# A change to a kernel

A Trainium2 kernel in raw Bass. Each change is traced through the code before it is run; then its result is given, and at the end why.

## The inputs

From the reference program:

~~~python
D_MODEL = 1024
BATCH = 1
SEQ = 512
DEPTH = 2
DEC_BATCH = 8
DEC_SEQ = 16
PAST_LEN = 256
CHUNK = 64
Q_BLOCK = 128
EPS = 1e-6
FOX_HEADS = 6
FOX_DIM = 64
FOX_W = FOX_HEADS * FOX_DIM
DSA_HEADS = 4
DSA_DIM = 64
DSA_W = DSA_HEADS * DSA_DIM
IDX_HEADS = 8
IDX_DIM = 32
TOPK_MAX = 256
MLA_HEADS = 6
MLA_Q_LORA = 256
MLA_KV_LORA = 128
MLA_NOPE = 64
MLA_ROPE = 32
MLA_V = 64
MLA_W = MLA_HEADS * MLA_V
ROPE_THETA = 10000.0
REL_BUCKETS = 32
REL_MAX_DIST = 128
D_FF = -(-8 * D_MODEL // (3 * 256)) * 256
IN_SPLITS = (FOX_W, FOX_W, FOX_W, FOX_HEADS,
             DSA_W, DSA_DIM, DSA_DIM, IDX_HEADS * IDX_DIM, IDX_DIM, IDX_HEADS,
             MLA_Q_LORA, MLA_KV_LORA, MLA_ROPE)
D_IN = sum(IN_SPLITS)
kernel_name = 'hybrid_streaming_encoder_step'
~~~

The reference program's inputs, by name, type and shape:

~~~text
x_prompt: float32 [1, 512, 1024]
x_sample: float32 [8, 16, 1024]
cache_fox_k: float32 [2, 8, 256, 6, 64]
cache_fox_v: float32 [2, 8, 256, 6, 64]
cache_fox_logf: float32 [2, 8, 256, 6]
cache_dsa_k: float32 [2, 8, 256, 64]
cache_dsa_v: float32 [2, 8, 256, 64]
cache_idx_k: float32 [2, 8, 256, 32]
cache_mla_ckv: float32 [2, 8, 256, 128]
cache_mla_kpe: float32 [2, 8, 256, 32]
rel_bias: float32 [32, 4]
norm_mix: float32 [2, 1024]
w_in: float32 [2, 1024, 2254]
fox_gq: float32 [2, 64]
fox_gk: float32 [2, 64]
fox_bf: float32 [2, 6]
dsa_gq: float32 [2, 64]
dsa_gk: float32 [2, 64]
idx_gk: float32 [2, 32]
mla_gqa: float32 [2, 256]
mla_wqb: float32 [2, 256, 576]
mla_gqn: float32 [2, 64]
mla_gqr: float32 [2, 32]
mla_gkv: float32 [2, 128]
mla_gkr: float32 [2, 32]
mla_wkvb: float32 [2, 128, 768]
mla_gkn: float32 [2, 64]
w_fox_out: float32 [2, 384, 1024]
w_dsa_out: float32 [2, 256, 1024]
w_mla_out: float32 [2, 384, 1024]
w_gate: float32 [2, 1024, 3072]
w_o: float32 [2, 1024, 1024]
norm_ffn: float32 [2, 1024]
w_ffn_in: float32 [2, 1024, 5632]
w_ffn_out: float32 [2, 2816, 1024]
~~~

## The kernel

This version passes the check below. Parts that the changes do not touch are left out, as marked.

~~~python
from contextlib import ExitStack
import concourse.bass as bass
from concourse import mybir
F32 = mybir.dt.float32
F32R = mybir.dt.float32r
BF16 = mybir.dt.bfloat16
ALU = mybir.AluOpType
ACT = mybir.ActivationFunctionType
AX = mybir.AxisListType
P = 128
D, DEPTH, SEQ, DECB, DECT, PAST = 1024, 2, 512, 8, 16, 256
FH, DH, MH, IH = 6, 4, 6, 8
HD, IDM, ROPE = 64, 32, 32
QL, KVL = 256, 128
DFF = 2816
TT = (SEQ + DECB * DECT) // P
# ... lines 17 to 68 left out
for _n, _w in (("ident", P), ("ones", P), ("tri", P), ("btri", P), ("suffix", P), ("fchunk", P), ("fdec", P), ("delta", DECT), ("bsel", DECB), ("cos", TT * ROPE),
# ... lines 70 to 75 left out
for _n, _w in (("eye", P), ("causal", P), ("chunk", P), ("mfox", 240), ("mall", 240), ("rsel", DECB * HD), ("gsel", FH * P), ("fsel", 4 * FH * DECT)):
# ... lines 77 to 81 left out
for _n, _w in (("gqa", QL), ("gkv", KVL), ("gkr", ROPE), ("gqr", ROPE), ("fgk", HD), ("dgk", HD),
               ("igk", IDM), ("fbf", FH)):
# ... lines 84 to 86 left out
FOX_ITEMS = [("fox", 2 * p + e, t) for p in range(FH // 2) for t in range(PT_TILES) for e in range(2)] + [("foxs", None, b) for b in range(DECB)]
MLA_ITEMS = [("mla", 2 * p + e, t) for p in range(MH // 2) for t in range(PT_TILES) for e in range(2)] + [("mlas", None, b) for b in range(DECB)]
DSA_ITEMS = [("dsa", h, t) for t in range(PT_TILES) for h in range(DH)] + [("dsas", None, b) for b in range(DECB)]
I_FOX, I_MLA, I_DSA = 0, len(FOX_ITEMS), len(FOX_ITEMS) + len(MLA_ITEMS)
ALL_ITEMS = FOX_ITEMS + MLA_ITEMS + DSA_ITEMS
N_ITEMS = len(ALL_ITEMS)
I_FOXS, I_MLAS, I_DSAS = I_MLA - DECB, I_DSA - DECB, N_ITEMS - DECB
# ... lines 94 to 96 left out
SIDE = [[] for _ in range(N_ITEMS + 6)]
for _b in range(DECB):
    SIDE[I_FOXS + 5 + _b].append(("foxs_out", _b))
# ... lines 100 to 103 left out
    SIDE[I_FOXS - 2 + _b].append(("foxs", _b))
    SIDE[I_DSAS - 2 + _b].append(("dsas_keys", _b))
for _t in range(TT):
    SIDE[I_FOXS + 2 + _t].append(("mla_turn", _t))
    SIDE[I_FOXS + 1 + _t].append(("mla_norm", _t))
    SIDE[I_FOXS + _t].append(("mla_expand", _t))
    SIDE[I_FOXS - 1 + _t].append(("mla_latent", _t))
# ... lines 111 to 117 left out
_ORDER = ("index_sum", "foxs_out", "mlas_out", "dsas_out", "mla_streams", "mla_turn", "mla_absorb", "mla_norm", "mlas_norm", "mla_expand", "mlas_keys", "mla_latent",
# ... lines 119 to 121 left out
_JOBS_OF = {"foxs_out": 1, "mlas_out": 1, "dsas_out": 1, "mla_streams": 1, "mla_turn": 4, "mla_absorb": 2, "mla_expand": 4, "mlas_keys": 2, "mla_latent": 1,
            "index": 1}
JOB, JOBS = {}, 0
DSA_ORDER = [TT - 1] + list(range(PT_TILES))
for _part, _jobs in ([(("dsa", _t), 2) for _t in DSA_ORDER] + [(("gate_sums", 0), 2), (("gate_past", 0), 1), (("weights", 0), 1)]
                     + [_part for _b in range(DECB) for _part in
                        [(("fox", _b - 2), 2)] * (0 <= _b - 2 < TT)]
                     + [(_p, 3 if _p == ("mla_expand", TT - 1) else _JOBS_OF[_p[0]]) for _side in SIDE for _p in _side if _p[0] in _JOBS_OF]):
    JOB[_part] = JOBS
# ... lines 131 to 136 left out
for _n, _item in enumerate(ALL_ITEMS):
    _sum += GATE_WEIGHT[_item[0]]
    while (len(GATE_AT) + 1 - GATE_FIRST) * _total <= (GATE_HALVES - GATE_FIRST) * _sum:
        GATE_AT.append(_n - _n % 2 if _n < I_FOXS else _n + 1 - _n % 2 if I_MLA <= _n < I_MLAS - 4
# ... lines 141 to 148 left out
HOME = {
# ... lines 150 to 152 left out
    "zd": 14848, "logf": 15232, "qzr": 15360, "at_dsa": 15360, "qf": 16256, "kn_mla": 16256, "qn_mla": 17792,
    "qrope": 19328, "ropet": 22400, "onehot": 22912, "gst": 23936, "bkrep": 26496, "at_fox": 26496, "ikrep": 29056,
    "masks_f32": 25472, "sq_a": 34176, "sq_b": 36480, "v_dsa": 38016, "kpe": 39296, "kt": 39936, "xt13": 39936,
    "gnorm": 40960, "g1": 40960, "ff_act": 45056, "act": 47616, "kf": 47616, "g3": 48640, "rope_new": 52224,
    "qzm": 52736, "wz": 53760, "ktb0": 53760, "rope_past1": 55040, "ctb1": 57088, "g6": 56320, "p_d": 57856, "mv": 60032, "g7": 64000,
    "qt": 66176, "relu": 66176, "g4": 71680, "p_i": 71904, "wkv": 78464, "g2": 79360, "wqb": 81536,
# ... lines 159 to 165 stand in the diff
for _part, _w in ([(("dsa", _t), 6) for _t in range(TT)] + [(("fox", _t), 12) for _t in range(TT)]
                  + [(("latent", _t), 3) for _t in range(TT)]
                  + [(_p, {"mla_expand": 18, "mlas_keys": 12}[_p[0]]) for _side in SIDE for _p in _side
                     if _p[0] in ("mla_expand", "mlas_keys")]):
    ROOT[_part] = len(ROOT_WIDTHS)
    ROOT_WIDTHS.append(_w)
RSLOT = 4
class Signal:
    def __init__(self, sem, per_layer=0, credit=0):
        self.sem, self.per_layer, self.credit = sem, per_layer, credit
    def at(self, layer, n):
        return layer * self.per_layer + (self.credit + n)
def build_program(nc, io):
    ctx = ExitStack()
    with ctx:
        def sig(name, per_layer=0, credit=0):
            return Signal(ctx.enter_context(nc.semaphore(name)), per_layer, credit)
# ... lines 183 to 201 left out
        def home(name, shape, dt=F32, of=None, off=0):
            at = r_pool + HOME[of or name] + off
            width = 2 if dt == BF16 else 4
            for n in shape[1:]:
                width *= n
            assert at + width <= nc.sbuf_usable_end, name
            return place(name, shape, at, dt)
# ... lines 209 to 218 left out
        wx_lo = [home("wx_lo0", [P, 1024], F32R, "sx", 4096), home("wx_lo1", [P, 1024], F32R, "sums")]
# ... lines 220 to 231 left out
        w8 = place("w8", [P, DECB], r_w8)
        top8 = place("top8", [P, 8], r_w8 + 32)
        x_sb = home("x_sb", [P, TT, D])
# ... lines 235 to 248 left out
        w_sums = home("w_sums", [P, SUMS, 512], F32, "sums")
# ... lines 250 to 258 left out
        p_v = home("p_v", [P, TT, 390])
# ... lines 260 to 264 left out
        wkv = home("wkv", [P, MH, 2 * HD])
        probs = home("probs", [P, 3, 512])
        probs_t = home("probs_t", [P, 4, 512])
# ... lines 268 to 272 left out
        qf, kf = (home(n, [P, FH // 2, SEQ]) for n in ("qf", "kf"))
# ... lines 274 to 276 left out
        logf = home("logf", [P, TT, FH])
        lf_t = home("lf_t", [P, 4, TT, FH], F32, "logf", 128)
        qn_fox, kn_fox = (home(n, [P, FH // 2, P]) for n in ("qn_fox", "kn_fox"))
        qz = home("qz", [P, 2, FH // 2, 96])
        ktb = [home(f"ktb{k}", [P, FH // 2, PAST], F32, f"ktb{k // 2}", 3072 * (k % 2)) for k in range(4)]
        lf_past = home("lf_past", [P, 2, 2, 120])
        cum_past = home("cum_past", [120, 2 * PAST])
# ... lines 284 to 290 stand in the diff
        qa = home("qa", [P, 2, MH, MD])
        ka = home("ka", [P, 2, MH, MD])
        qa_new = home("qa_new", [P, MH * MD], F32, "qa", 2304)
        ka_new = home("ka_new", [P, MH * HD], F32, "ka", 2304)
        qt, kt = (home(n, [MD, FH, SEQ]) for n in ("qt", "kt"))
        mv = home("mv", [P, PT_TILES, MH, HD])
        av = home("av", [P, 2, P])
        olt = home("olt", [P, MH, P])
        ckv_new = home("ckv_new", [P, KVL])
        qn_mla, kn_mla = (home(n, [P, FH // 2, P]) for n in ("qn_mla", "kn_mla"))
        qrope = home("qrope", [ROPE, MH, P])
        rope_new = home("rope_new", [ROPE, P])
        rope_past = [home(f"rope_past{k}", [ROPE, PAST], F32, f"rope_past{k // 2}", 1024 * (k % 2)) for k in range(4)]
        ckvc = home("ckvc", [P, DECB, 2, KVL])
        lat_scores = home("lat_scores", [P, 3, 2, MH * DECT])
        wkt, q_lat = home("wkt", [P, MH // 2, KVL]), home("q_lat", [P, MH, P])
        ctb = [home(f"ctb{k}", [P, PAST], F32, f"ctb{k // 2}", 1024 * (k % 2)) for k in range(4)]
        qzm = home("qzm", [P, 2, MH // 2, 96])
# ... lines 309 to 315 left out
        pen = home("pen", [P, 1152])
        sdec = home("sdec", [P, PAD + PAST + P])
        iktb = home("iktb", [P, 2, PAST])
        relus = home("relus", [P, 4, PAST + P])
        wz = home("wz", [P, DECB, P])
# ... lines 321 to 325 left out
        dv_past = home("dv_past", [P, DECB, 2, HD])
        ktbd = [home(f"ktbd{k}", [P, DECB // 2, PAST]) for k in range(2)]
# ... lines 328 to 336 left out
        def pen_of(t, a, b):
            return pen[:, PEN_AT[t] + a:PEN_AT[t] + b]
# ... lines 339 to 366 left out
        it_scores, it_max, it_exp, it_sum, it_tr, it_pt, it_pv, it_out = (
            sig(n, N_ITEMS) for n in ("it_scores", "it_max", "it_exp", "it_sum", "it_tr", "it_pt", "it_pv", "it_out"))
        it_norm = sig("it_norm", NORMED[-1])
        tp_done, tp_out = sig("tp_done", JOBS), sig("tp_out", JOBS)
        dsa_ready, fox_ready, latent_ready = (sig(n, TT) for n in ("dsa_ready", "fox_ready", "latent_ready"))
# ... lines 372 to 378 stand in the diff
        dv_in, ktbd_in = sig("dv_in", 16), [sig(f"ktbd_in{k}", 16) for k in range(2)]
        qz_ready, qzm_ready, zd_ready = (sig(n, DECB) for n in ("qz_ready", "qzm_ready", "zd_ready"))
        zi_ready, weights_ready, wz_ready = sig("zi_ready", 1), sig("weights_ready", 1), sig("wz_ready", 1)
        ix_done, ix_relu, ix_dec = (sig(n, DECB) for n in ("ix_done", "ix_relu", "ix_dec"))
        ix_used, sdec_made = sig("ix_used", len(IX_JOBS)), sig("sdec_made", 1)
        pen_ready, bias_in = sig("pen_ready", PT_TILES), sig("bias_in", 16 * 3 * DH)
        store_fox, store_mla, store_dsa = sig("store_fox", 3 * STORED), sig("store_mla", 2 * STORED), sig("store_dsa", 3 * STORED)
        dve_tick, pe_tick, pool_tick, sp_tick = (sig(n) for n in ("dve_tick", "pe_tick", "pool_tick", "sp_tick"))
# ... lines 387 to 428 left out
        block = ctx.enter_context(nc.Block())
        def own_wait(eng, tick):
            eng.sem_inc(tick.sem, 1)
        @block.sync
        def _(sp):
# ... lines 434 to 438 left out
            sp.dma_start(x_sb[:, 0, :], x_rows[0]).then_inc(x0_in[0].sem, 16)
            sp.dma_start(consts[:, 0:P], io["consts"][:, 0:P]).then_inc(ident_in.sem, 16)
            sp.dma_start(x_sb[:, 1, :], x_rows[1]).then_inc(x0_in[1].sem, 16)
            for L in range(DEPTH):
                def chunk(c, slot, width=1024, layer=L):
                    sp.wait_ge(lo_made.sem, lo_made.at(layer, c - 1))
                    own_wait(sp, sp_tick)
# ... lines 446 to 449 left out
                if L == 0:
                    chunk(0, 0, 2 * GROUPS[0][1])
                    chunk(1, 1, 2 * GROUPS[0][1])
                    sp.dma_start(x_sb[:, 2, :], x_rows[2]).then_inc(x0_in[2].sem, 16)
                    for t in range(3, TT):
                        sp.dma_start(x_sb[:, t, :], x_rows[t]).then_inc(x0_in[t].sem, 16)
                    sp.dma_start(consts[:, P:NCONST], io["consts"][:, P:NCONST]).then_inc(const_in.sem, 16)
                def past(name, b):
                    return io["cache_" + name][L, b].rearrange("(j p) n -> p j n", p=P)
                def all_past(name):
                    return io["cache_" + name][L].rearrange("b (j p) n -> p b j n", p=P)
                for c in range(4 if L else 2, C_GATE):
# ... lines 462 to 465 left out
                    if c == 8:
                        sp.wait_ge(w_used.sem, w_used.at(L, 2))
                        own_wait(sp, sp_tick)
                        sp.dma_start(lf_past[:, :, :, :], io["cache_fox_logf"][L]).then_inc(lf_in.sem, 16)
# ... lines 470 to 472 left out
                    if c == 4:
                        if L == 0:
                            sp.wait_ge(tab_early.sem, 1)
                            own_wait(sp, sp_tick)
                            sp.wait_ge(tab_late.sem, 1)
                            own_wait(sp, sp_tick)
                            sp.dma_start(io["bias_rows"].rearrange("h p n -> p h n"), bvec[:, :, :]).then_inc(tab_saved.sem, 16)
                            sp.wait_ge(masks_made.sem, 1)
                            own_wait(sp, sp_tick)
                        sp.wait_ge(y_out.sem, y_out.at(L, 0))
                        own_wait(sp, sp_tick)
                        sp.dma_start(iktb[:, :, :], io["cache_idx_kt"][L]).then_inc(iktb_in.sem, 16)
# ... lines 485 to 487 left out
                own_wait(sp, sp_tick)
# ... lines 489 to 493 left out
                own_wait(sp, sp_tick)
                sp.wait_ge(lf_log.sem, lf_log.at(L, 3))
                own_wait(sp, sp_tick)
                for t in range(TT):
                    k = p_qk[:, t, FH * HD:2 * FH * HD].rearrange("p (h d) -> p h d", d=HD)
                    sp.dma_start(out_rows("fox_k", L, t), k).then_inc(store_fox.sem, 16)
                    sp.dma_start(out_rows("fox_v", L, t), p_v[:, t, 0:FH * HD].rearrange("p (h d) -> p h d", d=HD)).then_inc(store_fox.sem, 16)
                    sp.dma_start(out_rows("fox_logf", L, t), logf[:, t, :]).then_inc(store_fox.sem, 16)
                def gate_store(k):
                    m, half = divmod(k, 2)
                    sp.wait_ge(g_moved.sem, g_moved.at(L, k + 1))
                    own_wait(sp, sp_tick)
# ... lines 506 to 512 left out
                sp.wait_ge(latent_ready.sem, latent_ready.at(L, TT))
                own_wait(sp, sp_tick)
                for t in range(TT):
                    sp.dma_start(out_rows("mla_ckv", L, t), p_m[:, t, QL:QL + KVL]).then_inc(store_mla.sem, 16)
                    sp.dma_start(out_rows("mla_kpe", L, t), kpe[:, t, :]).then_inc(store_mla.sem, 16)
                def fox_keys(b):
# ... lines 519 to 525 stand in the diff
                    sp.dma_start(rope_past[b % 4][:, :], io["cache_mla_kpet"][L, :, b, :]).then_inc(rope_in[b % 4].sem, 16)
                def bias_tables():
                    rows = io["bias_rows"]
                    for h in range(DH):
                        at = lambda off, ap: bass.AP(tensor=rows.tensor, offset=h * P * NTOK + off, ap=ap)
                        sp.dma_start(bias[:, h, :], at(P - 1, [[NTOK - 1, P], [1, 512]])).then_inc(bias_in.sem, 16)
                        r = slice(h * DECT, (h + 1) * DECT)
                        sp.dma_start(biasd[r, 0:PAST], at(PAST - 1, [[NTOK - 1, DECT], [1, PAST]])).then_inc(bias_in.sem, 16)
                        sp.dma_start(biasd[r, PAST:PAST + P].rearrange("p (b t) -> p b t", t=DECT),
                                     at(SEQ - 1, [[NTOK - 1, DECT], [0, DECB], [1, DECT]])).then_inc(bias_in.sem, 16)
                def gates_back(n):
                    sp.dma_start(graw[n][:, :, :], io["gates"][n]).then_inc(g_in.sem, 16)
                for step in range(N_ITEMS + 2):
# ... lines 539 to 541 left out
                    if step == 6:
                        sp.wait_ge(store_dsa.sem, store_dsa.at(L, STORED * 3))
                        own_wait(sp, sp_tick)
                        sp.wait_ge(store_fox.sem, store_fox.at(L, STORED * 3))
                        own_wait(sp, sp_tick)
                        sp.wait_ge(store_mla.sem, store_mla.at(L, STORED * 2))
                        own_wait(sp, sp_tick)
                        sp.wait_ge(it_scores.sem, it_scores.at(L, 6))
                        own_wait(sp, sp_tick)
                        for b in range(4):
                            fox_keys(b)
                    if step == 12:
                        sp.wait_ge(it_max.sem, it_max.at(L, 12))
                        own_wait(sp, sp_tick)
                        for b in range(2):
                            fox_values(b)
                    b = step - (I_FOXS - 2)
                    if 4 <= b < DECB:
# ... lines 560 to 568 stand in the diff
                        sp.wait_ge(it_max.sem, it_max.at(L, 39))
                        own_wait(sp, sp_tick)
                        for b in range(4):
                            latents(b)
                            rope_keys(b)
                        sp.dma_start(wkt[:, :, :], io["mla_wkvbt"][L]).then_inc(wkt_in.sem, 16)
                        sp.dma_start(ckvc[:, :, :, :], all_past("mla_ckv")).then_inc(ckvc_in.sem, 16)
                    b = step - (I_MLAS - 5)
                    if 4 <= b < DECB:
                        sp.wait_ge(tp_done.sem, tp_done.at(L, JOB["mlas_keys", b - 4] + 2))
                        own_wait(sp, sp_tick)
                        latents(b)
                    b = step - (I_MLAS - 2)
                    if 4 <= b < DECB:
                        sp.wait_ge(it_scores.sem, it_scores.at(L, I_MLAS + b - 3))
                        own_wait(sp, sp_tick)
                        rope_keys(b)
                    if step == 47:
                        sp.wait_ge(it_max.sem, it_max.at(L, 46))
                        own_wait(sp, sp_tick)
                        bias_tables()
                    if step == 71:
                        sp.wait_ge(it_max.sem, it_max.at(L, 70))
                        own_wait(sp, sp_tick)
                        sp.wait_ge(it_out.sem, it_out.at(L, 64))
                        own_wait(sp, sp_tick)
                        sp.dma_start(ktbd[0][:, :, :], io["cache_dsa_kt"][L, :, 0:4, :]).then_inc(ktbd_in[0].sem, 16)
                        sp.dma_start(dv_past[:, :, :, :], all_past("dsa_v")).then_inc(dv_in.sem, 16)
                    if step == 73:
                        sp.wait_ge(tp_out.sem, tp_out.at(L, JOB["mla_streams", 0] + 1))
                        own_wait(sp, sp_tick)
                        sp.dma_start(ktbd[1][:, :, :], io["cache_dsa_kt"][L, :, 4:8, :]).then_inc(ktbd_in[1].sem, 16)
                    if step == 73:
                        for half in range(2):
                            sp.wait_ge(g_out[half].sem, g_out[half].at(L, 16 * 3 * GATE_KEPT))
                            own_wait(sp, sp_tick)
                    if step in (73, 75, 77, 78, 79, 80):
                        sp.wait_ge(it_max.sem, it_max.at(L, step - 1))
                        own_wait(sp, sp_tick)
# ... lines 608 to 614 left out
                for n in range(KD - 2):
                    chunk(C_OUTS + 4 + n, n % 2)
                    if n == 1:
                        sp.wait_ge(y_used.sem, y_used.at(L, 9))
                        own_wait(sp, sp_tick)
                        if L:
                            sp.wait_ge(y_out.sem, y_out.at(L, 0))
                            own_wait(sp, sp_tick)
                    if n >= 1:
                        sp.dma_start(x_sb[:, n - 1, :], (y_rows if L else x_rows)[n - 1]).then_inc(x_in.sem, 16)
                sp.wait_ge(mix_ready.sem, mix_ready.at(L, KD))
                own_wait(sp, sp_tick)
# ... lines 627 to 629 left out
                def ff_chunk(c):
                    before = c - 4 if c >= C_FF + 6 else c - 2
                    if c < C_FF + 4 or c >= C_FF + 6:
                        sp.wait_ge(lo_made.sem, lo_made.at(L, MADE[before]))
                        own_wait(sp, sp_tick)
                    else:
                        sp.wait_ge(ln_tr.sem, ln_tr.at(L, 4 * TT))
                        own_wait(sp, sp_tick)
                    if before - before % 2 in FAST:
                        sp.wait_ge(sums_made.sem, sums_made.at(L, SUMS * (FAST.index(before - before % 2) + 1)))
                        own_wait(sp, sp_tick)
# ... lines 641 to 644 left out
                own_wait(sp, sp_tick)
# ... lines 646 to 650 left out
                for t in range(TT):
                    if L == DEPTH - 1 and t == TT - 1:
                        sp.wait_ge(x_added.sem, x_added.at(L, 7 * TT))
                        own_wait(sp, sp_tick)
                        sp.dma_start(y_rows[t][:, 0:512], x_sb[:, t, 0:512]).then_inc(y_out.sem, 16)
                    first = 512 if L == DEPTH - 1 and t == TT - 1 else 0
                    sp.wait_ge(x_added.sem, x_added.at(L, 7 * TT + t + 1))
                    own_wait(sp, sp_tick)
                    sp.dma_start(y_rows[t][:, first:D], x_sb[:, t, first:D]).then_inc(y_out.sem, 16)
            sp.wait_ge(y_out.sem, 16 * (TT * DEPTH + 1))
            sp.wait_ge(gnorm_in.sem, 16 * (2 * DEPTH + 1))
        @block.tensor
        def _(pe):
# ... lines 664 to 683 left out
            for L in range(DEPTH):
# ... lines 685 to 735 left out
                def column_tile(pair, c, w0, nk, x_pair):
                    for kk in range(nk):
                        for n, (w, x) in enumerate(w_of(c)):
                            for half in range(2):
                                mm = pe.matmul(ps[:, 2 * pair + half, 0:HALF],
# ... lines 741 to 744 left out
                def unread_products(n):
                    for _ in range(n):
# ... lines 747 to 778 left out
                def transposes(j, blocks):
# ... lines 780 to 784 left out
                    last.then_inc(tp_done.sem, 1)
                def block(a, n):
                    return bass.AP(tensor=a.tensor, offset=a.offset + n * P, ap=[list(a.ap[0]), [1, P]])
# ... lines 788 to 809 left out
                def scores(i):
# ... lines 811 to 815 left out
                    bank, past, new = i % 3, slice(0, PAST), slice(PAST, width)
# ... lines 817 to 820 left out
                    if i == I_MLA:
                        moved(JOB["mla_turn", TT - 1] + 4)
# ... lines 823 to 825 left out
                    elif kind in ("foxs", "mlas"):
# ... lines 827 to 837 left out
                        if kind == "mlas":
                            pe.matmul(ps[0:rows, bank, past], qzr[:, s, :], rope_past[t % 4][:, :], start=True, stop=False)
                            for m in range(2):
                                pe.matmul(ps[0:rows, bank, m * P:(m + 1) * P], lat_scores[:, t % 3, m, :], ident, start=False, stop=False)
                        q, spans = (qz, ((past, ktb[t % 4]), (new, kn_fox))) if kind == "foxs" else (qzm, ((new, kn_mla),))
                        for cols, keys in spans:
                            for pair in range(FH // 2):
                                r = slice(32 * pair, 32 * pair + 32)
                                pe.matmul(ps[r, bank, cols], q[:, s, pair, r], keys[:, pair, :], start=cols is past, stop=False)
                        if kind == "foxs":
                            pe.matmul(ps[0:rows, bank, past], msk("fsel", 96 * (t % 4), 96 * (t % 4) + 96, 120), gate_past[t // 4][:, :],
# ... lines 849 to 855 left out
                    else:
# ... lines 857 to 861 left out
                        pe.matmul(ps[0:rows, bank, past], zd[:, s, :], ktbd[t // 4][:, t % 4, :], start=True, stop=False)
# ... lines 863 to 865 left out
                def turn(i):
                    _, _, _, rows, blocks, _ = item_shape(i)
# ... lines 868 to 879 left out
                def pair_values(i):
                    kind, h, t, rows, blocks, _ = item_shape(i)
# ... lines 882 to 887 left out
                    for j in range(blocks):
                        for e in range(2):
                            v = {"fox": lambda: p_v[:, j, HD * (h - 1 + e):HD * (h + e)], "mla": lambda: mv[:, j, h - 1 + e, :],
                                 "dsa": lambda: v_dsa[:, j, :]}[kind]()
                            mm = pe.matmul(ps[HD * e:HD * e + HD, bank, 0:P], v, probs_t[:, (i - 1 + e) % 4, j * P:(j + 1) * P],
                                           start=j == 0, stop=j == blocks - 1)
                    mm.then_inc(it_pv.sem, 2)
                def values(i):
                    kind, h, t, rows, blocks, _ = item_shape(i)
# ... lines 897 to 900 left out
                    s, pt = t % 2, probs_t[:, i % 4, :]
                    if i == I_MLAS:
                        pe.wait_ge(cn_made.sem, cn_made.at(L, 1))
                        pe.wait_ge(ckvc_in.sem, ckvc_in.at(L, 16))
                    if i == I_DSAS:
                        pe.wait_ge(dv_in.sem, dv_in.at(L, 16))
                    pe.wait_ge(it_pt.sem, it_pt.at(L, i + 1))
                    pe.wait_ge(it_out.sem, it_out.at(L, i))
                    order = (2, 0, 1) if kind == "foxs" else range(blocks)
# ... lines 910 to 919 stand in the diff
                            c = ckvc[:, t, j, :] if j < 2 else ckv_new[:, :]
                            mm = pe.matmul(ps[0:96, 4, 0:KVL], pt[:, j * P:j * P + 96], c, start=first, stop=last)
                        if kind == "dsas":
                            v = dv_past[:, t, j, :] if j < 2 else v_dsa[:, TT - 1, :]
                            mm = pe.matmul(ps[0:rows, 4, 0:HD], pt[:, j * P:j * P + rows], v, start=first, stop=last)
                    mm.then_inc(it_pv.sem, 1)
                def beside(kind, n):
                    if (kind, n) not in JOB:
                        return
                    j, s = JOB[kind, n], n % 2
                    if kind == "index":
# ... lines 931 to 933 left out
                        pe.matmul(ps[:, bank, 0:(t + 1) * P], xt13[r, h // 4, t * P:(t + 1) * P],
                                  xt13[r, 2, 0:(t + 1) * P], start=True, stop=True).then_inc(tp_done.sem, 1)
                    if kind == "mla_latent":
                        pe.wait_ge(latent_ready.sem, latent_ready.at(L, n + 1))
                        transposes(j, [p_m[:, n, k * P:(k + 1) * P] for k in range(3)])
                    if kind == "mla_expand":
                        moved(JOB["mla_latent", n] + 1)
                        for half in range(2):
# ... lines 942 to 945 left out
                            mm.then_inc(tp_done.sem, 1)
                        for half in range(2 if n < PT_TILES else 1):
                            bank = bank_of(j + 2 + half)
                            pe.matmul(ps[:, bank, 0:384].rearrange("p (h d) -> p h d", h=MH), ct[:, s, 2, :],
                                      wkv[:, :, HD * half:HD * half + HD], start=True, stop=True).then_inc(tp_done.sem, 1)
                    if kind == "mla_turn":
# ... lines 952 to 956 left out
                        else:
                            transposes(j, [block(qa_new[:, :], pair) for pair in range(3)])
                            rope_cols = [qa_new[:, 384 + ROPE * h:384 + ROPE * h + ROPE] for h in range(MH)]
                            transposes(j + 1, rope_cols[0:4])
                            transposes(j + 2, rope_cols[4:6])
                            transposes(j + 3, [block(ka_new[:, :], pair) for pair in range(3)] + [kpe[:, TT - 1, :]])
                    if kind in ("foxs_out", "mlas_out", "dsas_out"):
                        i, rows = {"foxs_out": (I_FOXS, 96), "mlas_out": (I_MLAS, 96), "dsas_out": (I_DSAS, DH * DECT)}[kind]
                        pe.wait_ge(it_out.sem, it_out.at(L, i + n + 1))
                        transposes(j, [av[0:rows, s, :]])
                    if kind == "mla_streams":
                        moved(JOB["mlas_out", DECB - 1] + 1)
                        bank = bank_of(j)
                        for h in range(MH):
                            e, pair = h % 2, h // 2
                            mm = pe.matmul(ps[HD * e:HD * e + HD, bank, pair * P:(pair + 1) * P], wkv[:, h, HD:2 * HD], olt[:, h, :],
                                           start=True, stop=True)
                        mm.then_inc(tp_done.sem, 1)
                    if kind == "mlas_keys":
                        pe.wait_ge(ctb_in[n % 4].sem, ctb_in[n % 4].at(L, 16 * (n // 4 + 1)))
                        for m in range(2):
                            bank = bank_of(j + m)
                            pe.matmul(ps[:, bank, 0:384].rearrange("p (h d) -> p h d", h=MH), ctb[n % 4][:, m * P:(m + 1) * P],
                                      wkv[:, :, 0:HD], start=True, stop=True)
                            if n + m == 0:
                                moved(JOB["mla_absorb", 0] + 2)
                            pe.matmul(ps[:, bank, 384:384 + MH * DECT].rearrange("p (h t) -> p h t", h=MH), ctb[n % 4][:, m * P:(m + 1) * P],
                                      q_lat[:, :, DECT * n:DECT * n + DECT], start=True, stop=True).then_inc(tp_done.sem, 1)
                    if kind == "mla_absorb":
                        moved(JOB["mla_turn", TT - 1] + 4)
                        pe.wait_ge(wkt_in.sem, wkt_in.at(L, 16))
                        banks = [bank_of(j + e) for e in range(2)]
                        for pair in range(MH // 2):
                            for e in range(2):
                                r = slice(HD * e, HD * e + HD)
                                mm = pe.matmul(ps[:, banks[e], pair * P:(pair + 1) * P], wkt[r, pair, :], qn_mla[r, pair, :], start=True, stop=True)
                                if pair == MH // 2 - 1:
                                    mm.then_inc(tp_done.sem, 1)
# ... lines 995 to 997 left out
                for t in DSA_ORDER:
                    j = JOB["dsa", t]
                    transposes(j, [p_d[:, t, n * P:(n + 1) * P] for n in range(2)])
                    transposes(j + 1, [block(bkrep[:, t, :, :], 0), p_i[:, t, 0:P], p_i[:, t, P:2 * P], block(ikrep[:, t, :, :], 0)])
# ... lines 1002 to 1004 left out
                bank = bank_of(JOB["gate_sums", 0])
# ... lines 1006 to 1010 left out
                mm.then_inc(tp_done.sem, 1)
                bank = bank_of(JOB["gate_sums", 0] + 1)
                pe.matmul(ps[0:102, bank, 0:P], lfr[:, TT - 1, :], cst("btri"), start=True, stop=True).then_inc(tp_done.sem, 1)
                bank = bank_of(JOB["gate_past", 0])
                pe.wait_ge(lf_in.sem, lf_in.at(L, 16))
                for half in range(2):
                    at = PAST * half
                    pe.matmul(ps[0:120, bank, at:at + P], lf_past[:, half, 0, :], cst("suffix"), start=True, stop=False)
                    pe.matmul(ps[0:120, bank, at:at + P], lf_past[:, half, 1, :], cst("ones"), start=False, stop=True)
                    mm = pe.matmul(ps[0:120, bank, at + P:at + PAST], lf_past[:, half, 1, :], cst("suffix"), start=True, stop=True)
                mm.then_inc(tp_done.sem, 1)
                bank = bank_of(JOB["weights", 0])
                pe.wait_ge(weights_ready.sem, weights_ready.at(L, 1))
                pe.matmul(ps[:, bank, 0:DECB], block(expd[:, :, :], 0), cst("bsel"), start=True, stop=True).then_inc(tp_done.sem, 1)
                gate_half(1)
                def fox_transposes(t):
                    pe.wait_ge(fox_ready.sem, fox_ready.at(L, t + 1))
                    j = JOB["fox", t]
                    transposes(j, [p_qk[:, t, n * P:(n + 1) * P] for n in range(3)])
                    transposes(j + 1, [p_qk[:, t, n * P:(n + 1) * P] for n in range(3, 6)])
                def index_scores(i):
# ... lines 1032 to 1037 left out
                    for j in range(4):
                        r = slice(IDM * j, IDM * j + IDM)
                        pe.matmul(ps[:, j, 0:PAST], zi[r, i, :], iktb[r, i, :], start=True, stop=False)
# ... lines 1041 to 1044 left out
                def index_sums(i):
# ... lines 1046 to 1048 left out
                    for j in range(4):
                        r = slice(32 * j, 32 * j + 32)
                        mm = pe.matmul(ps[r, 4, 0:PAST + P], wz[:, 2 * j + i, r], relus[:, j, :], start=i == 0, stop=i == 1)
# ... lines 1052 to 1065 left out
                moved(JOB["fox", TT - 1] + 2)
# ... lines 1067 to 1191 left out
        @block.scalar
        def _(act):
# ... lines 1194 to 1198 left out
            for L in range(DEPTH):
# ... lines 1200 to 1204 left out
                def norm_hi(q):
                    def mean_square(t):
# ... lines 1207 to 1212 left out
                        act.activation(x_squares[:, :], x_sb[:, t, :], ACT.Square, scale=D ** -0.5,
# ... lines 1214 to 1245 left out
                proj = [lambda t: p_d[:, t, :], lambda t: p_i[:, t, :], lambda t: p_qk[:, t, 0:384],
                        lambda t: p_qk[:, t, 384:768], lambda t: p_v[:, t, :], lambda t: p_m[:, t, :]]
                for g, (_, width) in enumerate(GROUPS):
# ... lines 1249 to 1266 left out
                def move(j, make):
                    act.wait_ge(tp_done.sem, tp_done.at(L, j + 1))
# ... lines 1269 to 1297 left out
                def turned_out(i):
                    _, _, _, rows, blocks, _ = item_shape(i)
                    act.wait_ge(it_tr.sem, it_tr.at(L, i + 1))
                    if i >= 4:
                        act.wait_ge(it_pv.sem, it_pv.at(L, i - 3))
                    view = lambda a: a.rearrange("p (j r) -> p j r", r=P)[:, :, 0:rows]
                    copy(view(probs_t[:, i % 4, 0:blocks * P]), view(ps[:, 3, 0:blocks * P])).then_inc(it_pt.sem, 1)
                def normalise(i):
                    _, _, _, rows, blocks, width = item_shape(i)
# ... lines 1307 to 1311 left out
                def outputs(i):
                    kind, h, t, rows, _, _ = item_shape(i)
                    if pair_done(i) == 0:
                        return
                    act.wait_ge(it_pv.sem, it_pv.at(L, i + 1))
# ... lines 1317 to 1327 left out
                def beside(kind, n):
                    if (kind, n) not in JOB:
                        return
                    j, s = JOB[kind, n], n % 2
                    if kind == "index":
                        w = (IX_JOBS[n][0] + 1) * P
                        if n < 2:
                            act.wait_ge(ix_dec.sem, ix_dec.at(L, DECB))
# ... lines 1336 to 1338 left out
                    if kind == "mla_latent":
                        move(j, lambda b: copy(ct[:, s, :, :], as_blocks(b, 3)))
                    if kind == "mla_expand":
# ... lines 1342 to 1349 left out
                        def k_parts(b):
                            copy(ka[:, s, :, 0:HD], b[:, 0:384].rearrange("p (h c) -> p h c", h=MH))
# ... lines 1352 to 1368 left out
                    if kind == "mlas_keys":
                        act.wait_ge(sq_sum.sem, sq_sum.at(L, ROOT[kind, n]))
                        for m in range(2):
                            def k_parts(b):
                                copy(lat_scores[:, n % 3, m, :], b[:, 384:384 + MH * DECT])
# ... lines 1374 to 1384 left out
                    if kind == "mlas_out":
                        move(j, lambda b: copy(olt[:, :, DECT * n:DECT * n + DECT], b[:, 0:96].rearrange("p (h t) -> p h t", h=MH)))
# ... lines 1387 to 1389 left out
                for t in DSA_ORDER:
                    rows = slice(t * P, (t + 1) * P)
                    move(JOB["dsa", t], lambda b: copy(qtd[:, :, rows], as_blocks(b, 2), gcol[:, 1:2]))
# ... lines 1393 to 1395 left out
                    move(JOB["dsa", t] + 1, xt_parts)
# ... lines 1397 to 1400 left out
                move(JOB["gate_sums", 0], gate_rows)
# ... lines 1402 to 1404 left out
                move(JOB["gate_sums", 0] + 1, new_rows)
                def past_rows(b):
                    copy(cum_past[:, :], b[0:120, :])
# ... lines 1408 to 1410 left out
                move(JOB["gate_past", 0], past_rows)
                move(JOB["weights", 0], lambda b: copy(w8[:, :], b[:, 0:DECB]))
                def fox_moves(t):
                    j = JOB["fox", t]
# ... lines 1415 to 1417 left out
                    else:
                        move(j, lambda b: copy(qn_fox[:, :, :], as_blocks(b, 3), gcol[:, 0:1]))
                        move(j + 1, lambda b: copy(kn_fox[:, :, :], as_blocks(b, 3)))
                def index_relus(i):
# ... lines 1422 to 1424 left out
                    for j in range(4):
                        act.activation(relus[:, j, :], ps[:, j, 0:PAST + P], ACT.Relu).then_inc(ix_relu.sem, 1)
# ... lines 1427 to 1461 left out
                two = lambda pair: ps[:, 2 * pair:2 * pair + 2, 0:HALF]
# ... lines 1463 to 1549 left out
        @block.gpsimd
        def _(pool):
# ... lines 1552 to 1556 left out
            for L in range(DEPTH):
# ... lines 1558 to 1573 left out
                for n, width in enumerate(ROOT_WIDTHS):
# ... lines 1575 to 1578 left out
                    if n == 3 * TT:
                        pool.wait_ge(latent_ready.sem, latent_ready.at(L, TT))
                        pool.tensor_copy(ckv_new[:, :], p_m[:, TT - 1, QL:QL + KVL]).then_inc(cn_made.sem, 1)
# ... lines 1582 to 1627 left out
        @block.vector
        def _(dve):
# ... lines 1630 to 1638 left out
            for L in range(DEPTH):
# ... lines 1640 to 1646 left out
                def norm(q, added):
# ... lines 1648 to 1654 left out
                    def scaled(t):
# ... lines 1656 to 1658 left out
                        dve.scalar_tensor_tensor(xn[:, t % 2, :], x_sb[:, t, :], lnr[:, t:t + 1], gnorm[:, :], ALU.mult, ALU.mult).then_inc(ln_xn.sem, 1)
# ... lines 1660 to 1687 left out
                def row_added(L, og, index, c, bank0, t):
# ... lines 1689 to 1692 left out
                    x = x_sb[:, t, bass.ds(og * 512, 512)]
# ... lines 1694 to 1743 left out
                def fox_sums(t):
# ... lines 1745 to 1749 left out
                    step(sums_of(("fox", t), FH, sq_b[:, :], HD))
                    roots_of(("fox", t), [(0, 12, 1.0 / HD)])
                def fox_norm(t):
                    rooted(("fox", t))
                    qk = p_qk[:, t, :].rearrange("p (h d) -> p h d", d=HD)
                    step(mul(qk, qk, cols_bcast(root_of(("fox", t), 0, 2 * FH), HD)))
                    k = p_qk[:, t, 384:768].rearrange("p (h d) -> p h d", d=HD)
                    step(mul(k, k, rows_bcast(gn("fgk"), FH))).then_inc(fox_ready.sem, 1)
# ... lines 1758 to 1777 left out
                for c in range(1, C_GATE + 1):
                    if c > 1:
                        lo(c, c % 2, 2 * GROUPS[c // 4][1] if c < C_GATE else 1024)
                    for first, sums, norm_rows in ((9, dsa_sums, dsa_norm), (17, fox_sums, fox_norm)):
                        if first < c <= first + TT:
                            norm_rows(c - first - 1)
                        if first <= c < first + TT:
                            sums(c - first)
                    if c == 8:
                        dve.wait_ge(wq_in.sem, wq_in.at(L, 16 * 2))
                    if c == 23:
                        dve.wait_ge(proj_out.sem, proj_out.at(L, 5 * TT))
                        step(dve.tensor_tensor(z, p_v[:, :, FH * HD:FH * HD + FH], rows_bcast(gn("fbf"), TT), ALU.add))
# ... lines 1791 to 1795 left out
                for at in (0, 64, 96):
                    last = dve.tensor_copy(lfr[:, :, at:at + FH], logf[:, :, :])
                last.then_inc(lfr_made.sem, 1)
                dve.wait_ge(tp_out.sem, tp_out.at(L, JOB["dsa", TT - 1] + 2))
# ... lines 1800 to 1812 left out
                dve.wait_ge(tp_out.sem, tp_out.at(L, JOB["weights", 0] + 1))
                for m in range(DECB):
# ... lines 1815 to 1819 left out
                pieces = [(cum_past[:, PAST * k:PAST * k + PAST], gate_past[k][:, :], 120) for k in range(2)] + [(cum_new[:, :], gate_new[:, :], 102)]
# ... lines 1821 to 1834 left out
                dve.wait_ge(ix_dec.sem, ix_dec.at(L, DECB))
# ... lines 1836 to 1866 left out
                def beside(kind, n):
                    s = n % 2
                    if kind == "index_sum":
# ... lines 1870 to 1872 left out
                        dve.wait_ge(tp_out.sem, tp_out.at(L, JOB["index", n] + 1))
# ... lines 1874 to 1889 left out
                    if kind == "foxs":
                        if n == 0:
                            dve.wait_ge(fills_made.sem, fills_made.at(L, 3))
                        own_queries(qz[:, s, 0, :], qn_fox[:, :, :], n).then_inc(qz_ready.sem, 1)
                    if kind == "mla_expand":
                        dve.wait_ge(tp_out.sem, tp_out.at(L, JOB[kind, n] + 3))
# ... lines 1896 to 1901 left out
                    if kind == "mla_norm":
# ... lines 1903 to 1906 left out
                        step(mul(q_pe, q_pe, rows_bcast(gn("gqr"), MH)))
                        if n < PT_TILES:
                            mul(q, q, cols_bcast(root_of(part, 0, 6), HD))
                            mul(k, k, cols_bcast(root_of(part, 12, 18), HD))
                            dve.tensor_copy(ka[:, s, :, HD:MD], rows_bcast(kpe[:, n, :], MH))
                            rope(q_pe, q_pe, MH, n).then_inc(heads_ready.sem, 1)
                        else:
                            dve.wait_ge(tp_done.sem, tp_done.at(L, JOB["mla_turn", n - 1] + 4))
                            mul(qa_new[:, 0:384].rearrange("p (h d) -> p h d", d=HD), q, cols_bcast(root_of(part, 0, 6), HD))
                            mul(ka_new[:, :].rearrange("p (h d) -> p h d", d=HD), k, cols_bcast(root_of(part, 12, 18), HD))
                            rope(qa_new[:, 384:576].rearrange("p (h d) -> p h d", d=ROPE), q_pe, MH, n).then_inc(heads_ready.sem, 1)
                        dve.drain()
                    if kind == "mlas_keys":
                        dve.wait_ge(tp_out.sem, tp_out.at(L, JOB[kind, n] + 2))
# ... lines 1921 to 1924 left out
                    if kind == "mlas_norm":
# ... lines 1926 to 1932 left out
                        dst = qzr[:, s, :].rearrange("p (h t) -> p h t", h=MH)
# ... lines 1934 to 1938 left out
                def at_split(k0, nk, a):
                    dve.wait_ge(w_used.sem, w_used.at(L, C_OUTS))
                    dve.wait_ge(tp_out.sem, tp_out.at(L, JOB["mla_streams", 0] + 1))
# ... lines 1942 to 1968 left out
                two = lambda pair: ps[:, 2 * pair:2 * pair + 2, 0:HALF]
# ... lines 1970 to 2111 left out
def shape_constants():
# ... lines 2113 to 2118 left out
    pos = np.concatenate([np.arange(SEQ), PAST + np.tile(np.arange(DECT), DECB)]).reshape(TT, P)
# ... lines 2120 to 2124 left out
    rsel = (np.arange(P)[:, None, None, None] == DECT * np.arange(DECB)[None, :, None, None] + np.arange(DECT)) & np.ones((1, 1, DH, 1), bool)
    tables = {
# ... lines 2127 to 2131 left out
        "gsel": np.repeat((np.arange(P)[:, None] % 32 == np.arange(FH)) & (np.arange(P) // 32 != 1)[:, None], P, 1),
# ... lines 2133 to 2191 left out
        for at in (0, 64, 96):
# ... lines 2193 to 2220 left out
~~~

## The check

Each version is built for the chip and then run in the instruction-level simulator with its race detector on. The run must end, and the outputs must be finite and agree with the reference within bounds. A version can fail by a data race, a semaphore race, a deadlock, NaN or inf, wrong values, a read of memory that it has not written, or a refusal by the build. The simulator fills memory that was never written with NaN and refuses most reads of bytes that still belong to an earlier tile.

## Change 1, to the kernel above

~~~diff
--- before.py
+++ after.py
@@ -159,7 +159,7 @@
     "gate_new": 86144, "cum_new": 86400, "xt0": 87040, "sx": 88576, "qtd": 89600, "probs": 94720, "sg": 100864, "mixacc": 100864,
     "p_qk": 100864, "bias": 100864, "qa": 100864, "ct": 105472, "xn": 105984, "rx": 105984, "ktb1": 108544,
     "at_mla": 109056, "x_squares": 114176, "ub": 114176, "gate_past1": 116224, "g5": 116736,
-    "vc": 116736, "ckvc": 116736, "sums": 118272, "lf_past": 118272, "cum_past": 120192, "qn_fox": 122880, "probs_t": 124928, "iktb": 124928, "relus": 126976, "x_sb": 126464, "gate_past0": 124416, "pen": 133120,
+    "vc": 116736, "vc2_0": 5120, "vc2_1": 114688, "ckvc": 116736, "sums": 118272, "lf_past": 118272, "cum_past": 120192, "qn_fox": 122880, "probs_t": 124928, "iktb": 124928, "relus": 126976, "x_sb": 126464, "gate_past0": 124416, "pen": 133120,
     "av": 137728, "ckv_new": 138752, "g0": 139264, "p_v": 139264, "q_lat": 139264, "kn_fox": 147072,
 }
 ROOT, ROOT_WIDTHS = {}, []
@@ -284,7 +284,7 @@
         gate_past = [home(f"gate_past{k}", [120, PAST], BF16) for k in range(2)]
         cum_new = home("cum_new", [102, P])
         gate_new = home("gate_new", [102, P], BF16)
-        vc = [home(f"vc{k}", [P, 2, FH * HD], F32, "vc", 3072 * k) for k in range(2)]
+        vc = [[home(f"vc{k}_{j}", [P, MH * HD], F32, f"vc2_{j}" if k == 2 else "vc", 0 if k == 2 else 3072 * k + 1536 * j) for j in range(2)] for k in range(3)]
         kpe = home("kpe", [P, TT, ROPE])
         ropet = home("ropet", [P, 2, MH, ROPE])
         ct = home("ct", [P, 2, 3, P])
@@ -372,7 +372,7 @@
         heads_ready, lat_ready, wkt_in = sig("heads_ready", TT), sig("lat_ready", DECB), sig("wkt_in", 16)
         lf_abs, lf_log = sig("lf_abs", 1), sig("lf_log", 3)
         lfr_made, grow_made = sig("lfr_made", 1), sig("grow_made", 1)
-        vc_in = [[sig(f"vc_in{k}_{j}", 16 * DECB // 2) for j in range(2)] for k in range(2)]
+        vc_in = [[sig(f"vc_in{k}_{j}", 16 * len(range(k, DECB, 3))) for j in range(2)] for k in range(3)]
         ktb_in, ctb_in, rope_in = ([sig(f"{n}{k}", 16 * DECB // 4) for k in range(4)] for n in ("ktb_in", "ctb_in", "rope_in"))
         ckvc_in, cn_made = sig("ckvc_in", 16), sig("cn_made", 1)
         iktb_in, lf_in, gate_past_made = sig("iktb_in", 16), sig("lf_in", 16), sig("gate_past_made", 1)
@@ -519,7 +519,7 @@
                     sp.dma_start(ktb[b % 4][:, :, :], io["cache_fox_kt"][L, b].rearrange("(r p) n -> p r n", p=P)).then_inc(ktb_in[b % 4].sem, 16)
                 def fox_values(b):
                     for j in range(2):
-                        sp.dma_start(vc[b % 2][:, j, :], past("fox_v", b)[:, j, :]).then_inc(vc_in[b % 2][j].sem, 16)
+                        sp.dma_start(vc[b % 3][j][:, :], past("fox_v", b)[:, j, :]).then_inc(vc_in[b % 3][j].sem, 16)
                 def latents(b):
                     sp.dma_start(ctb[b % 4][:, :], io["cache_mla_ckvt"][L, b]).then_inc(ctb_in[b % 4].sem, 16)
                 def rope_keys(b):
@@ -560,9 +560,15 @@
                         sp.wait_ge(it_scores.sem, it_scores.at(L, I_FOXS + b - 3))
                         own_wait(sp, sp_tick)
                         fox_keys(b)
-                    b = step - (I_FOXS + 2)
-                    if 2 <= b < DECB:
-                        sp.wait_ge(it_pv.sem, it_pv.at(L, I_FOXS + b - 1))
+                    b = step - (I_FOXS + 1)
+                    if b == 2:
+                        sp.wait_ge(tp_done.sem, tp_done.at(L, JOB["mla_latent", TT - 1] + 1))
+                        own_wait(sp, sp_tick)
+                        sp.wait_ge(cn_made.sem, cn_made.at(L, 1))
+                        own_wait(sp, sp_tick)
+                        fox_values(b)
+                    if 3 <= b < DECB:
+                        sp.wait_ge(it_pv.sem, it_pv.at(L, I_FOXS + b - 2))
                         own_wait(sp, sp_tick)
                         fox_values(b)
                     if step == 40:
@@ -910,10 +916,10 @@
                     for j in order:
                         first, last = j == order[0], j == order[-1]
                         if kind == "foxs" and j < 2:
-                            pe.wait_ge(vc_in[s][j].sem, vc_in[s][j].at(L, 16 * (t // 2 + 1)))
+                            pe.wait_ge(vc_in[t % 3][j].sem, vc_in[t % 3][j].at(L, 16 * (t // 3 + 1)))
                         if kind == "foxs":
                             for pair in range(FH // 2):
-                                v = block(vc[s][:, j, :] if j < 2 else p_v[:, TT - 1, :], pair)
+                                v = block(vc[t % 3][j][:, :] if j < 2 else p_v[:, TT - 1, :], pair)
                                 r = slice(32 * pair, 32 * pair + 32)
                                 mm = pe.matmul(ps[r, 4, 0:P], pt[:, j * P + 32 * pair:j * P + 32 * pair + 32], v, start=first, stop=last)
                         if kind == "mlas":
~~~

### Trace

1. The diff, in order.
- `HOME` gains `vc2_0` at 5120 and `vc2_1` at 114688.
- `vc` changes from two `[P, 2, 384]` buffers to three slots of two `[P, 384]` halves. Slots 0 and 1 stay at `vc`, and slot 2 uses the new homes.
- `vc_in` becomes 3 x 2 semaphores, with per-layer totals `16 * len(range(k, DECB, 3))`.
- `fox_values` writes `vc[b % 3][j]` and increments `vc_in[b % 3][j]`.
- The SP schedule moves one step earlier. b = 2 waits on `tp_done` and `cn_made`, and b = 3..7 wait on `it_pv` at `I_FOXS + b - 2`.
- `values` waits and reads by `t % 3` and `t // 3`.

2. Addresses and shapes. One half is 384 x 4 = 1536 bytes.
- Slot 0 has halves at 116736 and 118272. Slot 1 has halves at 119808 and 121344, ending at 122880. This is the old 6144-byte span, and `qn_fox` starts at 122880.
- `vc2_1` spans 114688..116224, and `vc2_0` spans 5120..6656.
- The DMA destination `[P, 384]` matches `past("fox_v", b)[:, j, :]`.
- `block(vc[t % 3][j][:, :], pair)` takes offset pair*128 with 128 columns. Pair 2 ends at column 384, inside the half.
- The operand is still F32 in SBUF, legal as a moving operand, and the output still goes to bank 4.

3. Who else holds 114688..116224?
- `ktb1` starts at 108544 and holds two 3072-byte buffers, so it ends at 114688, exactly where the new half begins. `gate_past1` begins at 116224, exactly where it ends.
- `p_qk` starts at 100864. Five tiles of 768 x 4 = 3072 bytes end at 116224, so the new half lies on the k columns of tile 4.
- The last readers of those columns are the `fox_k` store and `fox_transposes(4)`. SP at step 6 waits for `store_fox` at `STORED * 3` and for `it_scores` at 6.
- PE runs `moved(JOB["fox", TT - 1] + 2)` before the items. The normalising DVE writes precede `fox_ready`, which PE waits for.
- The b = 2 load is issued at step 27, behind all of this. The overlap with `p_qk` closes.

4. Does a later tenant arrive too soon?
- `at_mla` starts at 109056. Its shape is not printed, so it may cover the new half. It is an output of the MLA items, whose first pair completes at item 33.
- The new half is read by foxs t = 2 and t = 5, items 26 and 29. `outputs` waits for `it_pv` at i + 1, and item 33's products follow item 29's in PE order. The Trainium skill's tensor engine page says matmuls start and complete in program order. No early overwrite follows.
- `x_squares` and `ub` at 114176 belong to normalisation and feed-forward phases outside the items. `bias` is 8192 bytes at 100864 and ends at 109056. `ct` ends at 108544.

5. Who holds 5120..6656? The `HOME` lines that name the low addresses are left out. The two new waits suggest `p_m`, whose columns are QL + KVL + ROPE = 416, giving 1664 bytes per tile and 8320 in all. Its printed readers are:
- The `mla_latent` transposes. PE issues them in order n = 0..4, and SP waits for `JOB["mla_latent", TT - 1] + 1`, which covers all five.
- The Pool copy `ckv_new <- p_m[:, TT - 1, ...]`, covered by `cn_made` at 1.
- The `mla_ckv` stores, covered by the `store_mla` wait at step 6.
- The DVE latent work, which precedes `latent_ready`; PE and Pool wait for it.

If the tenant is `p_m`, every printed reader is ordered. Other low tenants such as `ctb0` or `rope_past0` load at step 40 behind `it_max` at 39, long after item 29's products. The left-out addresses cannot be settled further.

6. Can the new `tp_done` wait form a cycle?
- `I_FOXS` = 3*4*2 = 24. `mla_latent` 4 sits in `SIDE[24 - 1 + 4]` = `SIDE[27]`. SP issues b = 2 at step 27 and blocks until PE runs that job.
- Item 26 needs the load in `values(26)`. If PE ran `values(26)` before side 27, both would hang.
- The PE step loop is left out. Printed hints place values late: `foxs_out` b is at `SIDE[I_FOXS + 5 + b]`, five steps after its scores, and the earlier code issued b only at step item + 2. Scores of three items occupy banks `i % 3`, and turning comes between scores and values. `values(26)` thus falls at about step 28 or 29, after side 27.
- Does `mla_latent` 4 need SP? It needs `latent_ready` 5, already required by SP's own `mla_ckv` stores before the item loop. `cn_made` comes from Pool at root n = 15, behind the same signal. Neither needs an SP action after step 27.
- `fox_keys(5)` stands before the new wait in step 27. `fox_keys(6)` belongs to step 28 and serves item 30, so a stall at step 27 does not starve PE before side 27.

7. Slot reuse.
- b = 3, step 28: waits for `it_pv` at 25, so item 24 (slot 0) is finished.
- b = 4, step 29: waits for 26, so item 25 (slot 1) is finished.
- b = 5, step 30: waits for 27, so item 26 (slot 2) is finished.
- b = 7, step 32: waits for 29, so item 28, t = 4 in slot 1, is finished.

The paired items leave `it_pv` at 24 at `I_FOXS`, because `pair_values` adds 2. The final products of an item include its p_v and vc reads in order (2, 0, 1), and the increment is on the last matmul. Reuse is safe.

8. Could starting one step earlier be circular? b = 3 at step 28 waits for item 24's values. The earlier code had that same threshold at the same step, for b = 2. At b = 7, step 32 waits for 29; the earlier code at step 32 (b = 6) also waited for 24 + 5 = 29. The thresholds per step are identical.

9. Semaphore counts. Lengths are 3, 3 and 2, so the per-layer totals are 48, 48 and 32. t = 0, 3, 6 wait for 16, 32, 48; t = 1, 4, 7 do likewise; t = 2, 5 wait for 16, 32. Layer 1 adds the same totals. Each half has its own semaphore, and its next DMA starts only after the prior reader completed, so no wait can be filled by a different load. The DMA page of the Trainium skill warns of two transfers in flight sharing one semaphore; that does not occur here. Two semaphores are added; the total cannot be formed from the printed lines.

10. Layer crossing. Layer 1 writes `p_qk` and `p_m` after the layer 0 items and feed-forward, far behind item 29. Steps 0..11 still use none of slot 2, and step 12 loads b = 0 and 1 into unchanged bytes.

11. Weighing. No fault follows from the printed lines. The riskiest access is slot 2's first load at step 27, over `p_qk` tile 4 and the low region. It is closed by the step 6 store and score waits plus `tp_done` of `mla_latent` 4 and `cn_made`. The residual doubt is the unseen low addresses and the PE step order. The forecast is a pass.

Verdict before the run: it passes the check (chance of passing: 82 in 100).

### Result

The version passed the check.

## Why change 1 passed

A near version read memory that it had not written, or went out of bounds:

~~~text
RuntimeError: Attempt to read data for sbuf tensor ktb1_148 (id: 105) accessed memory that's potentially conflicting with
  - vc2_0_161 (line 189, 
~~~

From that version to this one:

~~~diff
--- before.py
+++ after.py
@@ -160,5 +160,5 @@
     "p_qk": 100864, "bias": 100864, "qa": 100864, "ct": 105472, "xn": 105984, "rx": 105984, "ktb1": 108544,
     "at_mla": 109056, "x_squares": 114176, "ub": 114176, "gate_past1": 116224, "g5": 116736,
-    "vc": 116736, "vc2_0": 57856, "vc2_1": 114688, "ckvc": 116736, "sums": 118272, "lf_past": 118272, "cum_past": 120192, "qn_fox": 122880, "probs_t": 124928, "iktb": 124928, "relus": 126976, "x_sb": 126464, "gate_past0": 124416, "pen": 133120,
+    "vc": 116736, "vc2_0": 5120, "vc2_1": 114688, "ckvc": 116736, "sums": 118272, "lf_past": 118272, "cum_past": 120192, "qn_fox": 122880, "probs_t": 124928, "iktb": 124928, "relus": 126976, "x_sb": 126464, "gate_past0": 124416, "pen": 133120,
     "av": 137728, "ckv_new": 138752, "g0": 139264, "p_v": 139264, "q_lat": 139264, "kn_fox": 147072,
 }
@@ -554,5 +554,5 @@
                         sp.wait_ge(it_max.sem, it_max.at(L, 12))
                         own_wait(sp, sp_tick)
-                        for b in range(3):
+                        for b in range(2):
                             fox_values(b)
                     b = step - (I_FOXS - 2)
@@ -562,4 +562,10 @@
                         fox_keys(b)
                     b = step - (I_FOXS + 1)
+                    if b == 2:
+                        sp.wait_ge(tp_done.sem, tp_done.at(L, JOB["mla_latent", TT - 1] + 1))
+                        own_wait(sp, sp_tick)
+                        sp.wait_ge(cn_made.sem, cn_made.at(L, 1))
+                        own_wait(sp, sp_tick)
+                        fox_values(b)
                     if 3 <= b < DECB:
                         sp.wait_ge(it_pv.sem, it_pv.at(L, I_FOXS + b - 2))
~~~

The easiest place to break is slot 2 of `vc`, placed over bytes with other tenants. The half at 114688..116224 lies between the end of HOME `ktb1` (108544 + 6144 = 114688) and `gate_past1` at 116224, over tile 4 k columns of `p_qk`, whose stores and transposes are ordered before step 27. The half at 5120 likely reuses `p_m`, whose home is not printed. The waits on `tp_done` for `JOB["mla_latent", TT - 1] + 1` and on `cn_made` order its last PE and Pool readers before `fox_values(2)`.

The near version put `vc2_0` at 57856..59392. There `ktb[1]` occupies 53760 + 3072 = 56832 to 59904. `fox_keys(1)` loaded it at step 6, `for b in range(3)` wrote `vc2_0` at step 12, and item 25 reads the keys later. The message names exactly `ktb1_148` and `vc2_0_161`. The address 5120 removes this overlap. The later load and its `tp_done` wait serve the new address; moving the load alone would leave both tensors live, since `fox_keys(5)` refills `ktb[1]` at step 27. The deciding rule comes from the message: the simulator refuses most reads of bytes since written under another tensor.

The trace in hindsight. The forecast was right. Steps 3 to 6 decided it: the tenants of both new halves, then the two added waits. Step 5 inferred `p_m` from the waits and left the low addresses open, and step 6 inferred the PE step order from `SIDE` offsets, as both sets of lines are left out. The pass settles, for the simulator, that the 5120 home conflicts with no live tensor and that waiting at step 27 closes no cycle. The chip was not run.

To carry over. When a buffer gains a slot at a hand-chosen address, list every tensor covering those bytes, including offset members of a shared home, and check that each tenant's last read precedes the first load and that its next write follows the slot's last read.
